# Reordering of the differential-attention tail of each mixer turn on the tensor, scalar and vector engines

A Trainium2 kernel in raw Bass, reviewed for correctness before it was run.

## The reference

~~~python
import math
import jax, jax.numpy as jnp
from jax import lax
import numpy as np
D_MODEL = 1024
BATCH = 1
SEQ = 512
DEPTH = 2
SB_HEADS = 8
SB_HEAD_DIM = 64
SB_WIDTH = SB_HEADS * SB_HEAD_DIM
DIFF_HEADS = 4
DIFF_QK_DIM = 64
DIFF_V_DIM = 2 * DIFF_QK_DIM
DIFF_QK_WIDTH = DIFF_HEADS * 2 * DIFF_QK_DIM
DIFF_V_WIDTH = DIFF_HEADS * DIFF_V_DIM
ROPE_THETA = 500000.0
ROT_DIM = DIFF_QK_DIM // 4
Q_BLOCK = 128
IN_COLS = 3 * SB_WIDTH + 2 * DIFF_QK_WIDTH + DIFF_V_WIDTH + 2 * D_MODEL
PEER_HEADS = 8
PEER_N_KEYS = 128
PEER_N_EXPERTS = PEER_N_KEYS * PEER_N_KEYS
PEER_TOPK = 16
PEER_QUERY_DIM = 256
PEER_HALF_DIM = PEER_QUERY_DIM // 2
PEER_CHUNK = 128
NORM_EPS = 1e-6
kernel_name = "hybrid_sb_diffattn_peer_adaln"
def rmsnorm(x, g):
    xf = x.astype(jnp.float32)
    y = xf * lax.rsqrt(jnp.mean(xf * xf, axis=-1, keepdims=True) + NORM_EPS)
    return (y * g.astype(jnp.float32)).astype(x.dtype)
def rope_tables(seq_len):
    pos = jnp.arange(seq_len, dtype=jnp.float32)
    inv_freq = 1.0 / (ROPE_THETA ** (jnp.arange(0, ROT_DIM, 2, dtype=jnp.float32) / ROT_DIM))
    ang = pos[:, None] * inv_freq[None, :]
    return jnp.cos(ang), jnp.sin(ang)
def partial_rope(t, cos, sin):
    tf = t.astype(jnp.float32)
    half = ROT_DIM // 2
    t1 = tf[..., :half]
    t2 = tf[..., half:ROT_DIM]
    rot = jnp.concatenate([t1 * cos - t2 * sin, t2 * cos + t1 * sin], axis=-1)
    return jnp.concatenate([rot, tf[..., ROT_DIM:]], axis=-1).astype(t.dtype)
def stick_breaking_attention(q, k, v):
    B, H, S, d = q.shape
    nb = S // Q_BLOCK
    qb = q.reshape(B, H, nb, Q_BLOCK, d).transpose(2, 0, 1, 3, 4)
    kf = k.astype(jnp.float32)
    vf = v.astype(jnp.float32)
    key_pos = jnp.arange(S)
    scale = 1.0 / math.sqrt(d)
    def block(args):
        qi, i = args
        z = jnp.einsum('bhqd,bhkd->bhqk', qi.astype(jnp.float32), kf) * scale
        q_pos = i * Q_BLOCK + jnp.arange(Q_BLOCK)
        mask = key_pos[None, :] < q_pos[:, None]
        log_fail = jnp.where(mask, jax.nn.log_sigmoid(-z), 0.0)
        after = lax.cumsum(log_fail, axis=3, reverse=True) - log_fail
        w = jnp.where(mask, jnp.exp(jax.nn.log_sigmoid(z) + after), 0.0)
        return jnp.einsum('bhqk,bhkd->bhqd', w, vf)
    out = lax.map(block, (qb, jnp.arange(nb)))
    return out.transpose(1, 2, 0, 3, 4).reshape(B, H, S, d).astype(v.dtype)
def diff_attention(q, k, v, lam):
    B, H, _, S, d = q.shape
    dv = v.shape[-1]
    nb = S // Q_BLOCK
    qb = q.reshape(B, H, 2, nb, Q_BLOCK, d).transpose(3, 0, 1, 2, 4, 5)
    kf = k.astype(jnp.float32)
    vf = v.astype(jnp.float32)
    key_pos = jnp.arange(S)
    scale = 1.0 / math.sqrt(d)
    def block(args):
        qi, i = args
        s = jnp.einsum('bhcqd,bhckd->bhcqk', qi.astype(jnp.float32), kf) * scale
        q_pos = i * Q_BLOCK + jnp.arange(Q_BLOCK)
        mask = key_pos[None, :] <= q_pos[:, None]
        p = jax.nn.softmax(jnp.where(mask, s, -jnp.inf), axis=-1)
        w = p[:, :, 0] - lam * p[:, :, 1]
        return jnp.einsum('bhqk,bhkd->bhqd', w, vf)
    out = lax.map(block, (qb, jnp.arange(nb)))
    return out.transpose(1, 2, 0, 3, 4).reshape(B, H, S, dv).astype(v.dtype)
def token_mixer(h, w_in, gate_b, lam_params, subln_g, w_b_sb, w_b_diff, w_out, cos, sin, lam_init):
    B, S, _ = h.shape
    proj = h @ w_in
    sizes = [SB_WIDTH, SB_WIDTH, SB_WIDTH, DIFF_QK_WIDTH, DIFF_QK_WIDTH, DIFF_V_WIDTH, D_MODEL]
    splits = [int(s) for s in np.cumsum(sizes)]
    sb_q, sb_k, sb_v, d_q, d_k, d_v, g_sb_pre, g_diff_pre = jnp.split(proj, splits, axis=-1)
    def heads(t, n, d):
        return t.reshape(B, S, n, d).transpose(0, 2, 1, 3)
    y_sb = stick_breaking_attention(heads(sb_q, SB_HEADS, SB_HEAD_DIM),
                                    heads(sb_k, SB_HEADS, SB_HEAD_DIM),
                                    heads(sb_v, SB_HEADS, SB_HEAD_DIM))
    y_sb = y_sb.transpose(0, 2, 1, 3).reshape(B, S, SB_WIDTH)
    dq = d_q.reshape(B, S, DIFF_HEADS, 2, DIFF_QK_DIM).transpose(0, 2, 3, 1, 4)
    dk = d_k.reshape(B, S, DIFF_HEADS, 2, DIFF_QK_DIM).transpose(0, 2, 3, 1, 4)
    dq = partial_rope(dq, cos, sin)
    dk = partial_rope(dk, cos, sin)
    lp = lam_params.astype(jnp.float32)
    lam = jnp.exp(jnp.sum(lp[0] * lp[1])) - jnp.exp(jnp.sum(lp[2] * lp[3])) + lam_init
    y_diff = diff_attention(dq, dk, heads(d_v, DIFF_HEADS, DIFF_V_DIM), lam)
    y_diff = rmsnorm(y_diff, subln_g) * (1.0 - lam_init)
    y_diff = y_diff.transpose(0, 2, 1, 3).reshape(B, S, DIFF_V_WIDTH)
    g_sb = jax.nn.sigmoid(g_sb_pre + gate_b[:D_MODEL])
    g_diff = jax.nn.sigmoid(g_diff_pre + gate_b[D_MODEL:])
    merged = g_sb * (y_sb @ w_b_sb) + g_diff * (y_diff @ w_b_diff)
    return merged @ w_out
def peer_mixer(h, wq, subkeys, u, v):
    B, S, D = h.shape
    q = (h @ wq).astype(jnp.float32).reshape(B, S, PEER_HEADS, 2, PEER_HALF_DIM)
    scores = jnp.einsum('bshcd,hcnd->bshcn', q, subkeys.astype(jnp.float32))
    s_top, i_top = lax.top_k(scores, PEER_TOPK)
    cand = s_top[..., 0, :, None] + s_top[..., 1, None, :]
    cand_idx = i_top[..., 0, :, None] * PEER_N_KEYS + i_top[..., 1, None, :]
    cand = cand.reshape(B, S, PEER_HEADS, PEER_TOPK * PEER_TOPK)
    cand_idx = cand_idx.reshape(B, S, PEER_HEADS, PEER_TOPK * PEER_TOPK)
    best, pos = lax.top_k(cand, PEER_TOPK)
    expert_idx = jnp.take_along_axis(cand_idx, pos, axis=-1)
    gates = jax.nn.softmax(best, axis=-1)
    T = B * S
    E = PEER_HEADS * PEER_TOPK
    nc = T // PEER_CHUNK
    hc = h.reshape(nc, PEER_CHUNK, D)
    ic = expert_idx.reshape(nc, PEER_CHUNK, E)
    gc = gates.reshape(nc, PEER_CHUNK, E)
    def chunk(args):
        hh, ii, gg = args
        u_sel = jnp.take(u, ii, axis=0)
        a = jnp.einsum('cd,ced->ce', hh.astype(jnp.float32), u_sel.astype(jnp.float32))
        act = jax.nn.gelu(a, approximate=False) * gg
        v_sel = jnp.take(v, ii, axis=0)
        return jnp.einsum('ce,ced->cd', act, v_sel.astype(jnp.float32))
    out = lax.map(chunk, (hc, ic, gc))
    return out.reshape(B, S, D).astype(h.dtype)
def setup_inputs(seed: int = 0) -> dict:
    key = jax.random.key(seed)
    ks = jax.random.split(key, 20)
    f32 = jnp.float32
    D = D_MODEL
    nrm = lambda k, shape, s: jax.random.normal(k, shape, f32) * s
    return {
        "x": nrm(ks[0], (BATCH, SEQ, D), 1.0),
        "c": nrm(ks[1], (BATCH, D), 1.0),
        "norm1_g": 1.0 + nrm(ks[2], (DEPTH, D), 0.02),
        "norm2_g": 1.0 + nrm(ks[3], (DEPTH, D), 0.02),
        "ada_w": nrm(ks[4], (DEPTH, D, 6 * D), 0.5 * D ** -0.5),
        "ada_b": nrm(ks[5], (DEPTH, 6 * D), 0.02),
        "w_in": nrm(ks[6], (DEPTH, D, IN_COLS), D ** -0.5),
        "gate_b": nrm(ks[7], (DEPTH, 2 * D), 0.02),
        "diff_lambda": nrm(ks[8], (DEPTH, 4, DIFF_QK_DIM), 0.1),
        "diff_subln_g": 1.0 + nrm(ks[9], (DEPTH, DIFF_V_DIM), 0.02),
        "w_branch_sb": nrm(ks[10], (DEPTH, SB_WIDTH, D), SB_WIDTH ** -0.5),
        "w_branch_diff": nrm(ks[11], (DEPTH, DIFF_V_WIDTH, D), DIFF_V_WIDTH ** -0.5),
        "w_out": nrm(ks[12], (DEPTH, D, D), D ** -0.5),
        "peer_wq": nrm(ks[13], (DEPTH, D, PEER_HEADS * PEER_QUERY_DIM), D ** -0.5),
        "peer_subkeys": nrm(ks[14], (DEPTH, PEER_HEADS, 2, PEER_N_KEYS, PEER_HALF_DIM), PEER_HALF_DIM ** -0.5),
        "peer_u": nrm(ks[15], (DEPTH, PEER_N_EXPERTS, D), D ** -0.5),
        "peer_v": nrm(ks[16], (DEPTH, PEER_N_EXPERTS, D), 1.0),
        "final_g": 1.0 + nrm(ks[17], (D,), 0.02),
    }
def reference(x, c, norm1_g, norm2_g, ada_w, ada_b, w_in, gate_b, diff_lambda, diff_subln_g,
              w_branch_sb, w_branch_diff, w_out, peer_wq, peer_subkeys, peer_u, peer_v, final_g):
    S = x.shape[1]
    cos, sin = rope_tables(S)
    c_act = jax.nn.silu(c)
    for i in range(DEPTH):
        lam_init = 0.8 - 0.6 * math.exp(-0.3 * i)
        mod = c_act @ ada_w[i] + ada_b[i]
        shift1, scale1, gate1, shift2, scale2, gate2 = jnp.split(mod[:, None, :], 6, axis=-1)
        h = rmsnorm(x, norm1_g[i]) * (1.0 + scale1) + shift1
        y = token_mixer(h, w_in[i], gate_b[i], diff_lambda[i], diff_subln_g[i],
                        w_branch_sb[i], w_branch_diff[i], w_out[i], cos, sin, lam_init)
        x = x + (gate1 * y).astype(x.dtype)
        h = rmsnorm(x, norm2_g[i]) * (1.0 + scale2) + shift2
        y = peer_mixer(h, peer_wq[i], peer_subkeys[i], peer_u[i], peer_v[i])
        x = x + (gate2 * y).astype(x.dtype)
    return rmsnorm(x, final_g)
_drawn_inputs = setup_inputs
def setup_inputs(seed=0):
    import zlib
    import numpy as np
    out = dict(_drawn_inputs(seed))
    spreads = {}
    factors = {'gate_b': 4.031, 'diff_subln_g': 3.279, 'final_g': 2.872}
    for name, (base, spread) in spreads.items():
        noise = np.random.default_rng([zlib.crc32(name.encode()), seed]).standard_normal(out[name].shape)
        drawn = base * np.exp(spread * noise) if base else spread * noise
        out[name] = __import__('jax').numpy.asarray(drawn.astype(out[name].dtype))
    for name, factor in factors.items():
        out[name] = (out[name] * factor).astype(out[name].dtype)
    return out
~~~

## The kernel before

This version passed the check below.

Parts that the change does not touch are left out, as marked.

~~~python
import math
from contextlib import ExitStack
import numpy as np
import concourse.bass as bass
from concourse import mybir
F32 = mybir.dt.float32
U32 = mybir.dt.uint32
ALU = mybir.AluOpType
ACT = mybir.ActivationFunctionType
AX = mybir.AxisListType
P = 128
D = 1024
KD = D // P
SEQ = 512
CH = SEQ // P
DEPTH = 2
HD = 64
TURNS = 4
MT = D // P
N_KEYS = 128
N_EXPERTS = N_KEYS * N_KEYS
HEADS = 8
TOPK = 16
EPS = 1e-6
ROT = 16
ROPE_THETA = 500000.0
SCALE = 1.0 / math.sqrt(HD)
MOD_BLOCKS = 6 * D // 512
FIRST_BLOCKS = 4
TURN_BLOCKS = MOD_BLOCKS // TURNS
GATE1, SHIFT2, GAIN2, GATE2, SHIFT1, GAIN1 = range(6)
RING = 8
GCH = 2
UNITS = HEADS * GCH
ROWS = 2 * TOPK
DT0 = GCH * P
ND = CH - GCH
NT = ND * P
TILES = N_KEYS
HALF = TILES // 2
STREAM = 4
STREAMED = 2 * TILES
BATCH = 8
P_ACT = 3
NB = NT // BATCH
BLOCKS = 4
G_START = 302
G_BANK = [6, 4]
KEPT = 4
ENDS = [0, 8, 16, 24, 32, 40, 44, 48]
HEAD_ROWS = 21
G_ROW = 175
G_END = 192
KEEP0 = 16 * 23
KEEP1 = 16 * 27
LOWEST = -3.0e38
KEY = 256.0
LAM_INIT = [0.8 - 0.6 * math.exp(-0.3 * i) for i in range(DEPTH)]
IDENT, NEG_UPPER, NEG_ONES, STRICT, NEG_MASK, ROPE_PERM = range(6)
N_CONST = 6
Y_BANK = [6, 0, 6, 0]
OUT_BANK = [0, 2, 4, 0]
TR_BANK = [[4, 6, 0, 2], [0, 2, 4, 2]]
A_WQKV = 0
A_SOFT = 6144
A_W = 7168
A_QKV = 8192
A_L = 12288
A_P = 16384
A_WT = 18432
A_YN = 19456
A_ROPE = 19712
A_YSB = 20736
A_YD = 22784
A_MERGED = 24832
A_SIG = 28928
A_WOUT = 8192
A_MW = 0
A_ADAW = 24832
A_ACC = 28928
A_BIAS = 30464
A_RING = 0
A_QW = 20736
A_QST = 23040
A_OUT_TMP = 24064
A_ACT = 8192
A_SC0 = 24576
A_STREAM = 24832
A_H2 = 28928
A_Q1 = 30976
A_APART = 32512
A_TOPK = 33024
A_ADAW2 = 32256
ARENA = 34304
def build(nc, io, out):
    with ExitStack() as ctx:
        def sb(name, shape, dt=F32):
            return ctx.enter_context(nc.sbuf_tensor(name, shape, dt))
        def sem(name):
            return ctx.enter_context(nc.semaphore(name))
        ps = ctx.enter_context(nc.psum_tensor("ps", [P, 8, 512], F32))
# ... lines 102 to 149 left out
        L = part(A_L, 2, CH, SEQ)
# ... lines 151 to 217 left out
        x_dram = nc.dram_tensor("x_scratch", (P, CH, D), F32, kind="Internal").ap()
        gate_dram = nc.dram_tensor("gate_scratch", (P, NB, BATCH * HALF), F32, kind="Internal").ap()
        mod_dram = nc.dram_tensor("mod_scratch", (P, 2, D), F32, kind="Internal").ap()
        S = {n: sem(n) for n in (
# ... lines 222 to 241 left out
        def C(n):
            return const[:, n, :]
        def qcols(kb):
            return SEQ - P * kb
        block = ctx.enter_context(nc.Block())
        @block.sync
        def _(sp):
# ... lines 249 to 277 left out
            for l in range(DEPTH):
# ... lines 279 to 288 left out
                for g in (1, 0, 2):
                    sp.wait_ge(proj[g], l * TURNS + 1)
                    sp.dma_start(w_qkv[:, g], io["w_qkv"][bass.ds(l * TURNS * 6 + g, 1)]
                                 .rearrange("a p k n -> p (a k) n")).then_inc(w_in[g], 16)
                sp.wait_ge(S["layer_done"], l + 1)
                sp.wait_ge(S["pe_acc"], FIRST_BLOCKS)
                sp.wait_ge(S["zeros_done"], l + 2)
                for t in range(TURNS):
# ... lines 297 to 303 left out
                    def load_w(g):
                        sp.wait_ge(proj[g], i + 1)
                        park()
                        sp.dma_start(w_qkv[:, g], io["w_qkv"][bass.ds(i * 6 + g, 1)]
                                     .rearrange("a p k n -> p (a k) n")).then_inc(w_in[g], 16)
                    for b in range(3):
                        if t > 0:
# ... lines 311 to 318 left out
                load_g(l, 1)
                sp.wait_ge(proj[5], TURNS * l + TURNS + 1)
                park()
                with sp.Fori(0, MT // 2) as m2:
# ... lines 323 to 423 left out
        def _(pe):
# ... lines 425 to 435 left out
            def mod_block(n, slot):
                pe.wait_ge(S["acc_done"], 2 * n + 2)
                pe.wait_ge(S["mod_evac"], n)
                pe.matmul(ps[:, 6, :], ones[:, :], mod_acc[:, slot, :], start=True, stop=True).then_inc(S["mod_mm"], 1)
            def transposes(l, which, ch, h):
                n = l * 2 * CH + which * CH + ch
# ... lines 442 to 465 left out
            def first_scores(l):
                for c in range(2):
                    pe.wait_ge(S["qst0_ev"], 2 * l + c + 1)
                    pe.matmul(ps[:, 6 + c, 0:P], q_st[:, c, 0:P], q_w[:, c, KD, :],
                              start=True, stop=True).then_inc(S["sc0_done"], 1)
            def project(i, g, bank):
                pe.wait_ge(w_in[g], 16 * i + 16)
                for k in range(KD):
                    last = pe.matmul(ps[:, bank, :], w_qkv[:, g, k, :], hT[:, k, :], start=(k == 0), stop=(k == KD - 1))
                last.then_inc(proj[g], 1)
            def query(l, head, c):
                n = (l * HEADS + head) * 2 + c
# ... lines 478 to 535 left out
            def value_tiles(l, half):
# ... lines 537 to 550 left out
                if half == 1:
                    for c in range(ND):
                        for e in range(HALF - STREAM, HALF):
# ... lines 554 to 561 left out
                            elif e == HALF - 1:
                                last.then_inc(S["v_done"], 1)
            def project_v(g, bank, chunks):
                for c in chunks:
                    for k in range(KD):
                        last = pe.matmul(ps[:, bank, c * P:(c + 1) * P], hT[:, k, c * P:(c + 1) * P],
                                         w_qkv[:, g, k, :], start=(k == 0), stop=(k == KD - 1))
                return last
            def key_products(i, ks):
                for k in ks:
                    last = pe.matmul(ps[:, 1, :], w_qkv[:, 1, k, :], hT[:, k, :], start=(k == 0), stop=(k == KD - 1))
                return last
            def mix(i, last_turn):
                pe.wait_ge(S["dq_ready"], i + 1)
                project(i, 0, 0)
                n0 = FIRST_BLOCKS + TURN_BLOCKS * i
                pe.wait_ge(w_in[2], 16 * i + 16)
                pe.wait_ge(S["yd_ev"], i + 1)
                project_v(2, 7, range(CH)).then_inc(proj[2], 1)
                mod_block(n0, 0)
                def project_half(g, bank, ks):
                    for k in ks:
                        last = pe.matmul(ps[:, bank, :], w_qkv[:, g, k, :], hT[:, k, :], start=(k == 0), stop=(k == KD - 1))
                    return last
                def logits(p):
                    kb = CH - 1 - p
                    if p == 0:
                        pe.wait_ge(S["q_ev"], i + 1)
                        pe.wait_ge(S["k_ev"], i + 1)
                        pe.wait_ge(S["p_exp"], 8 * i + 1)
                    elif p == 1:
                        pe.wait_ge(S["wt_ev"], CH * i + 1)
                    else:
                        pe.wait_ge(S["w_exp"], 8 * i + 2 * p - 2)
                    for h in range(2):
                        r = slice(HD * h, HD * h + HD)
                        pe.matmul(ps[:, 2 + 2 * (p % 2) + h, 0:qcols(kb)], sb_k[r, kb * P:(kb + 1) * P],
                                  sb_q[r, kb * P:SEQ], start=True, stop=True).then_inc(S["z_done"], 1)
                def sums(p):
                    kb = CH - 1 - p
                    for h in range(2):
                        bank = 2 + 2 * (p % 2) + h
                        pe.wait_ge(S["L_done"], 8 * i + 2 * p + h + 1)
                        last = pe.matmul(ps[:, bank, 0:qcols(kb)], C(NEG_UPPER), L[:, h, kb, 0:qcols(kb)],
                                         start=False, stop=(kb == CH - 1), skip_group_check=True)
                        if p >= 2:
                            pe.wait_ge(S["T_done"], 4 * i + 2 * p + h - 3)
                        if p >= 1:
                            last = pe.matmul(ps[:, bank, P:qcols(kb)], C(NEG_ONES), L[:, h, kb + 1, 0:qcols(kb + 1)],
                                             start=False, stop=True, skip_group_check=True)
                        last.then_inc(S["b_done"], 1)
                def values(p):
                    kb = CH - 1 - p
                    if p == 0:
                        pe.wait_ge(S["v_ev"], i + 1)
                        pe.wait_ge(S["mod_evac"], n0 + TURN_BLOCKS)
                    pe.wait_ge(S["w_masked"], 8 * i + 2 * p + 2)
                    for h in range(2):
                        pe.matmul(ps[HD * h:HD * h + HD, 6, kb * P:SEQ], sb_v[:, kb * P + HD * h:kb * P + HD * h + HD],
                                  w_att[2 * (p % 2) + h][:, 0:qcols(kb)], start=(kb == CH - 1), stop=(kb == 0),
                                  skip_group_check=True).then_inc(S["pv_done"], 1)
                logits(0)
                logits(1)
                project(i, 3, 0)
                mod_block(n0 + 1, 1)
                sums(0)
                pe.wait_ge(w_in[4], 16 * i + 16)
                project_half(4, 1, range(0, 4))
                logits(2)
                project_half(4, 1, range(4, KD)).then_inc(proj[4], 1)
                sums(1)
                mod_block(n0 + 2, 2)
                pe.wait_ge(S["dqraw_ev"], i + 1)
                pe.matmul(ps[:, 0, :], C(ROPE_PERM), dq_raw, start=True, stop=True).then_inc(S["rope_mm"], 1)
                values(0)
                logits(3)
                pe.wait_ge(w_in[5], 16 * i + 16)
                project_v(5, 7, [0])
                sums(2)
                pe.wait_ge(S["dkraw_ev"], i + 1)
                pe.matmul(ps[:, 1, :], C(ROPE_PERM), dk_raw, start=True, stop=True).then_inc(S["rope_mm"], 1)
                values(1)
                project_v(5, 7, [1]).then_inc(S["dv_mm"], 1)
                sums(3)
                values(2)
                values(3)
                pe.wait_ge(S["dq_ready"], i + 2)
                pe.wait_ge(S["dk_ready"], i + 2)
                for step in range(CH + 3):
                    if step < CH:
                        for c in range(2):
                            v = 2 * step + c
                            if v >= 2:
                                pe.wait_ge(S["p_exp"], 8 * i + v)
                            r = slice(HD * c, HD * c + HD)
                            pe.matmul(ps[:, 2 + c, 0:(step + 1) * P], dq[r, step * P:(step + 1) * P],
                                      dk[r, 0:(step + 1) * P], start=True, stop=True).then_inc(S["s_done"], 1)
                    if step == 0:
                        pe.wait_ge(S["dv_ev"], 2 * i + 1)
                        project_v(5, 7, [2])
                    if step == 1:
                        project_v(5, 7, [3]).then_inc(proj[5], 1)
                    if 2 <= step < CH + 1 and not last_turn:
                        if step == 2:
                            pe.wait_ge(w_in[1], 16 * i + 32)
                        key_products(i + 1, [2 * step - 4])
                    if 1 <= step <= CH:
                        q = step - 1
                        pe.wait_ge(S["dw_done"], CH * i + q + 1)
                        if q < 2:
                            pe.wait_ge(S["w_exp"], 8 * i + 8)
                        else:
                            pe.wait_ge(S["wt_ev"], CH * i + q)
                        for kb in range(q + 1):
                            last = pe.transpose(ps[:, 4 + q % 2, kb * P:(kb + 1) * P],
                                                prob[:, 2 * (q % 2), kb * P:(kb + 1) * P], C(IDENT))
                        last.then_inc(S["wt_done"], 1)
                    if 2 <= step < CH + 1 and not last_turn:
                        key_products(i + 1, [2 * step - 3])
                    if step == CH + 1 and not last_turn:
                        key_products(i + 1, [6])
                    if 2 <= step <= CH + 1:
                        q = step - 2
                        pe.wait_ge(S["wt_ev"], CH * i + q + 2)
                        if q == 0:
                            pe.wait_ge(S["ysb_ev"], i + 1)
                            pe.wait_ge(S["dv_ev"], 2 * i + 1)
                        if q == 2:
                            pe.wait_ge(S["dv_ev"], 2 * i + 2)
                        for kb in range(q + 1):
                            last = pe.matmul(ps[:, Y_BANK[q], q * P:(q + 1) * P], w_t[:, q % 2, kb * P:(kb + 1) * P],
                                             d_v[:, kb * P:(kb + 1) * P], start=(kb == 0), stop=(kb == q))
                        last.then_inc(S["y_done"], 1)
                    if step == CH + 1 and not last_turn:
                        key_products(i + 1, [7]).then_inc(proj[1], 1)
                    if step >= 3:
                        q = step - 3
                        pe.wait_ge(S["yn_done"], CH * i + q + 1)
                        if q == 0:
                            pe.wait_ge(S["dv_ev"], 2 * i + 2)
                        pe.transpose(ps[:, 7, q * P:(q + 1) * P], y_n[:, q % 2, :], C(IDENT)).then_inc(S["yt_done"], 1)
            pe.wait_ge(S["c_act_done"], 1)
            pe.wait_ge(S["bias_in"], 16)
            for n in range(FIRST_BLOCKS):
                bank, at = 5 + n % 2, 2 * n + 1
                pe.wait_ge(ada_in[at % 3], 16 * (at // 3) + 16)
                if n >= 2:
                    pe.wait_ge(S["mod_evac"], n - 1)
                pe.matmul(ps[:, bank, 256:512], ones[:, :], bias_first[:, n, 256:512], start=True, stop=False)
                for k in range(KD):
                    last = pe.matmul(ps[:, bank, 256:512], h_row[:, k * P:(k + 1) * P], ada_w[at % 3][:, k, :],
                                     start=False, stop=(k == KD - 1))
                last.then_inc(S["pe_acc"], 1)
                pe.wait_ge(S["acc_done"], 2 * n + 2)
                pe.matmul(ps[:, bank, 0:256], ones[:, :], mod_acc[:, n % TURN_BLOCKS, 0:256],
                          start=True, stop=True).then_inc(S["mod_mm"], 1)
            pe.wait_ge(S["const_in"], 4 * 16)
            pe.matmul(ps[:, 7, 0:P], ones[:, :], C(STRICT), start=True, stop=True).then_inc(S["iota_mm"], 1)
            for l in range(DEPTH):
                for ch in range(CH):
                    transposes(l, 0, ch, h1)
                pe.wait_ge(S["hT_ev"], 4 * CH * l + 2 * CH)
                park()
                project(l * TURNS, 1, 1)
                with pe.Fori(0, TURNS - 1) as t:
                    mix(l * TURNS + t, False)
                mix(l * TURNS + TURNS - 1, True)
                pe.wait_ge(S["yd_ev"], TURNS * l + TURNS + 1)
                park()
# ... lines 731 to 776 left out
        def _(act):
            def park():
                act.sem_inc(S["parked_act"], 1)
            def start_root(dst, total, n):
                act.drain()
                act.activation(dst, total, ACT.Ln, scale=1.0 / n, bias=eps[:, :])
                act.drain()
                return act.activation(dst, dst, ACT.Exp, scale=-0.5)
            act.sem_inc(S["p_exp"], 1)
            act.sem_inc(S["wt_ev"], 1)
            act.sem_inc(S["yd_ev"], 1)
# ... lines 788 to 816 left out
            def norm2(l):
                for ch in range(CH):
# ... lines 819 to 821 left out
                    if ch == 1:
                        for c in range(2):
                            act.wait_ge(S["sc0_done"], 2 * l + c + 1)
                            act.copy(sc0[:, c, :], ps[:, 6 + c, 0:P]).then_inc(S["sc0_ev"], 1)
                    if ch < 2:
                        hT_out(l, 1, ch)
                    if ch == 0:
                        for c in range(2):
                            act.wait_ge(S["query0_done"], 2 * l + c + 1)
                            act.copy(q_st[:, c, 0:P], ps[:, 6 + c, 0:P]).then_inc(S["qst0_ev"], 1)
                hT_out(l, 1, 2)
                hT_out(l, 1, 3)
            def stage_query(l, head, c):
                n = (l * HEADS + head) * 2 + c
                act.wait_ge(S["query_done"], n + 1)
                act.wait_ge(S["sc_done"], n + 1)
                act.copy(q_st[:, c, :], ps[:, c, :]).then_inc(S["qst_ev"], 1)
            def stage_scores(l, head):
                if head == 0:
# ... lines 841 to 854 left out
            def gates(l, j):
                act.wait_ge(S["topk_done"], UNITS * l + j + 1)
                act.activation(gexp[:, j % 2, :], best[:, j % 2, :], ACT.Exp, bias=nbest[:, j % 2:j % 2 + 1],
                               accum_out=gsum[:, j % 2:j % 2 + 1]).then_inc(S["gate_exp"], 1)
            def gates_t(l, i):
                act.wait_ge(S["td_done"], HEADS * ND * l + 4 * i + 4)
                act.activation(gexp_t, less_t[:, i % 2, :, :], ACT.Exp).then_inc(S["exp_t_done"], 1)
            def gelu_dots(l, j):
                act.wait_ge(S["dots_done"], UNITS * l + j + 1)
                act.activation(gel[:, j % 2, :], dots[:, j % 2, :], ACT.Gelu).then_inc(S["gelu_done"], 1)
            def picks_out(l):
                for c in range(ND):
                    of = slice(c * P, (c + 1) * P)
                    act.wait_ge(S["pt_done"], ND * l + c + 1)
                    act.mul(pqgT[:, 0:2, of], ps[:, 6 + c, 0:2 * P].rearrange("p (a n) -> p a n", a=2), KEY)
                    act.copy(pqgT[:, 2, of], ps[:, 6 + c, 2 * P:3 * P]).then_inc(S["pq_ev"], 1)
                    act.mul(pqgT[:, 3, of], ps[:, 6 + c, 2 * P:3 * P], -1.0)
                act.drain()
# ... lines 873 to 898 left out
            def u_out(l, half, tile):
# ... lines 900 to 902 left out
                for h in range(2):
                    act.wait_ge(S["ut_done"], 2 * n + h + 1)
                    act.copy(u_turned[:, tile % 2, h * 512:(h + 1) * 512], ps[:, 4 + h, :]).then_inc(S["ut_ev"], 1)
            def act_tile(l, half, tile):
                if tile + 1 < HALF:
# ... lines 908 to 910 left out
            def channel_mix(l):
                for hd in range(HEADS):
# ... lines 913 to 915 left out
                    if hd == 0:
                        u_out(l, 0, 0)
                    if hd % 2 == 0 and hd > 0:
                        gates_t(l, hd // 2 - 1)
                    if hd in (1, 2, 4, 5, 7):
# ... lines 921 to 943 left out
            def mix(i, t):
                act.wait_ge(proj[0], i + 2)
                act.mul(sb_q, ps[:, 0, :], SCALE).then_inc(S["q_ev"], 1)
                n0 = FIRST_BLOCKS + TURN_BLOCKS * i
                act.wait_ge(proj[2], i + 2)
                act.copy(sb_v, ps[:, 7, :]).then_inc(S["v_ev"], 1)
                mod_evac(n0, TURN_BLOCKS * t)
                def soften(p):
# ... lines 952 to 958 left out
                    for h in range(2):
                        act.activation(soft[:, h, 0:n], soft[:, h, 0:n], ACT.Exp, scale=-1.0)
                    act.drain()
                    for h in range(2):
                        act.activation(soft[:, h, 0:n], soft[:, h, 0:n], ACT.Ln, bias=1.0).then_inc(S["ln_done"], 1)
                def weigh(p):
                    n = qcols(CH - 1 - p)
                    for h in range(2):
                        act.wait_ge(S["b_done"], 8 * i + 2 * p + h + 1)
                        act.wait_ge(S["pv_done"], 8 * i + 2 * p + h + 1)
                        act.activation(w_att[2 * (p % 2) + h][:, 0:n], ps[:, 2 + 2 * (p % 2) + h, 0:n],
                                       ACT.Exp).then_inc(S["w_exp"], 1)
                soften(0)
                soften(1)
                act.wait_ge(proj[3], i + 2)
                act.mul(dq_raw, ps[:, 0, :], SCALE).then_inc(S["dqraw_ev"], 1)
                mod_evac(n0 + 1, TURN_BLOCKS * t + 1)
                weigh(0)
                soften(2)
                act.wait_ge(proj[4], i + 2)
                act.copy(dk_raw, ps[:, 1, :]).then_inc(S["dkraw_ev"], 1)
                weigh(1)
                mod_evac(n0 + 2, TURN_BLOCKS * t + 2)
                soften(3)
                weigh(2)
                weigh(3)
                act.wait_ge(S["dv_mm"], i + 1)
                act.copy(d_v[:, 0:2 * P], ps[:, 7, 0:2 * P]).then_inc(S["dv_ev"], 1)
                for step in range(CH + 2):
                    if step == 2:
                        act.wait_ge(proj[5], i + 2)
                        act.copy(d_v[:, 2 * P:SEQ], ps[:, 7, 2 * P:SEQ]).then_inc(S["dv_ev"], 1)
                    if step < CH:
                        for c in range(2):
                            v = 2 * step + c
                            n = (step + 1) * P
                            act.wait_ge(S["max_done"], 8 * i + v + 1)
                            if step >= 2:
                                act.wait_ge(S["wt_done"], CH * i + step - 1)
                            act.activation(prob[:, 2 * (step % 2) + c, 0:n], ps[:, 2 + c, 0:n], ACT.Exp,
                                           bias=nmax[:, v:v + 1], accum_out=zsum[:, v:v + 1]).then_inc(S["p_exp"], 1)
                    if 1 <= step <= CH:
                        q = step - 1
                        act.wait_ge(S["wt_done"], CH * i + q + 1)
                        act.wait_ge(S["y_done"], CH * i + q + 1)
                        act.copy(w_t[:, q % 2, 0:(q + 1) * P], ps[:, 4 + q % 2, 0:(q + 1) * P]).then_inc(S["wt_ev"], 1)
                    if step >= 2:
                        q = step - 2
                        act.wait_ge(S["y_done"], CH * i + q + 3)
                        act.activation(junk_y, ps[:, Y_BANK[q], q * P:(q + 1) * P], ACT.Square,
                                       accum_out=yss[:, q:q + 1])
                        start_root(yroot0[:, q:q + 1], yss[:, q:q + 1], P).then_inc(S["y_sq"], 1)
                act.wait_ge(S["yt_done"], CH * i + CH)
                park()
                act.copy(y_d[:, bass.ds(t, 1), :].rearrange("p a n -> p (a n)"), ps[:, 7, :]).then_inc(S["yd_ev"], 1)
            act.preload_act_table_set("natural_log_exp_and_others")
            for n in range(FIRST_BLOCKS):
                act.wait_ge(S["mod_mm"], n + 1)
                at = (MOD_BLOCKS - FIRST_BLOCKS + n) * 512
                act.copy(mod[:, :, :].rearrange("p a d -> p (a d)")[:, at:at + 512],
                         ps[:, 5 + n % 2, :]).then_inc(S["mod_evac"], 1)
            act.wait_ge(S["iota_mm"], 1)
            act.copy(iota[:, :], ps[:, 7, 0:P]).then_inc(S["iota_ev"], 1)
            act.wait_ge(S["const_in"], 4 * 16)
            act.wait_ge(S["x_in"], 16)
            for l in range(DEPTH):
                act.preload_act_table_set("natural_log_exp_and_others")
                norm1(l)
                act.wait_ge(S["lam_summed"], l + 1)
                act.activation(lam_exp[:, :], lam_sum[:, :], ACT.Exp).then_inc(S["lam_exped"], 1)
                with act.Fori(0, TURNS) as t:
                    mix(l * TURNS + t, t)
                with act.Fori(0, MT // 2) as m2:
                    for s in range(2):
                        m = l * MT + m2 * 2 + s
                        act.wait_ge(S["merged_done"], m + 1)
                        for b in range(2):
                            act.wait_ge(m_mm[s], 4 * (l * (MT // 2) + m2) + b + 5)
                            park()
                            act.activation(sig[:, s, b, :], ps[:, 4 * s + b, :], ACT.Sigmoid,
                                           bias=gate_b[:, bass.ds(b * MT + m2 * 2 + s, 1)]).then_inc(S["sig_done"], 1)
                act.preload_act_table_set("natural_log_exp_and_others")
                norm2(l)
# ... lines 1042 to 1048 left out
        def _(pool):
            def park():
                pool.sem_inc(S["parked_pool"], 1)
            for l in range(DEPTH):
                with pool.Fori(0, TURNS) as t:
                    i = l * TURNS + t
                    for u in range(2 * CH):
                        pool.wait_ge(S["w_exp"], 8 * i + u + 1)
                        park()
                        pool.affine_select(out=w_att[u % 4][:, 0:P], in_=w_att[u % 4][:, 0:P], compare_op=ALU.is_gt,
                                           fill=0.0, base=0, pattern=[[1, P]], channel_multiplier=-1
                                           ).then_inc(S["w_masked"], 1)
                def read_kept(r, half):
                    slot = r % KEPT
                    pool.wait_ge(S["kept_used"], 2 * NB * l + NB * half + r + 1)
                    park()
                    if half == 0 and r < KEPT:
                        pool.wait_ge(kept_out[slot], 16 * (NB // KEPT) * l + 16 * (NB // KEPT))
                        park()
# ... lines 1068 to 1088 left out
        def _(dve):
# ... lines 1090 to 1104 left out
            dve.tensor_copy(h_row[:, :].rearrange("p (k m) -> p k m", k=KD),
                            c_act[:, :].unsqueeze(2).broadcast_to([P, KD, P])).then_inc(S["c_act_done"], 1)
            def mod_acc_block(turn, b, slot, bias):
                for half in range(2):
                    at = 2 * b + half
                    dve.wait_ge(ada_in[at % 3], 16 * (2 * turn + at // 3) + 16)
                    cols = slice(half * 256, half * 256 + 256)
                    acc = mod_acc[:, slot, cols]
                    for k in range(KD):
                        last = dve.scalar_tensor_tensor(acc, ada_w[at % 3][:, k, :], c_act[:, k:k + 1],
                                                        bias[:, cols] if k == 0 else acc, ALU.mult, ALU.add)
                        if k < KD - 1:
                            dve.drain()
# ... lines 1118 to 1130 left out
            def norm_gain(l, which):
                gain = mod[:, GAIN2 if which else GAIN1, :]
                dve.wait_ge(S["g_in"], 32 * l + 16 * which + 16)
                dve.wait_ge(S["mod_evac"], l * MOD_BLOCKS + (MOD_BLOCKS if which else 0) + FIRST_BLOCKS)
                dve.scalar_tensor_tensor(gain, gain, 1.0, g_row[:, :], ALU.add, ALU.mult).then_inc(S["norm_gain"], 1)
            def norm_rows(ch, which, h):
                shift, gain = (mod[:, SHIFT2, :], mod[:, GAIN2, :]) if which else (mod[:, SHIFT1, :], mod[:, GAIN1, :])
                dve.scalar_tensor_tensor(h[:, ch, :], x[:, ch, :], rstd[:, ch:ch + 1], gain, ALU.mult, ALU.mult)
                dve.drain()
                dve.tensor_tensor(h[:, ch, :], h[:, ch, :], shift, ALU.add).then_inc(S["norm_h"], 1)
            def rope(i, which, raw, dst, bank, done):
                if which:
                    dve.wait_ge(S["dkraw_ev"], i + 1)
                else:
                    dve.wait_ge(S["dqraw_ev"], i + 1)
                dve.tensor_tensor(rope_tmp[:, 0, :], raw, cos_t, ALU.mult)
# ... lines 1147 to 1151 left out
            def mix(i, t):
                dve.wait_ge(S["bias_in"], 16 * i + 32)
                for b in range(TURN_BLOCKS - 1):
                    mod_acc_block(i, FIRST_BLOCKS + b, b, bias0[:, b, :])
                    if b == 0:
                        dve.wait_ge(proj[1], i + 2)
                        dve.tensor_copy(sb_k, ps[:, 1, :]).then_inc(S["k_ev"], 1)
                for p in range(CH):
                    kb = CH - 1 - p
                    n = qcols(kb)
                    for h in range(2):
                        dve.wait_ge(S["ln_done"], 8 * i + 2 * p + h + 1)
                        dve.scalar_tensor_tensor(L[:, h, kb, 0:n], ps[:, 2 + 2 * (p % 2) + h, 0:n], 0.0, soft[:, h, 0:n],
                                                 ALU.max, ALU.add)
                    dve.drain()
                    for h in range(2):
                        dve.tensor_tensor(L[:, h, kb, 0:P], L[:, h, kb, 0:P], C(STRICT), ALU.mult).then_inc(S["L_done"], 1)
                    dve.drain()
                    if p == 0:
                        mod_acc_block(i, FIRST_BLOCKS + 2, 2, bias0[:, 2, :])
                    if p >= 2:
                        for h in range(2):
                            dve.wait_ge(S["b_done"], 8 * i + 2 * p + h - 1)
                            dve.tensor_tensor(L[:, h, kb + 1, P:qcols(kb + 1)], L[:, h, kb + 1, P:qcols(kb + 1)],
                                              L[:, h, kb + 2, 0:qcols(kb + 2)], ALU.add).then_inc(S["T_done"], 1)
                    if p == 2:
                        rope(i, 0, dq_raw, dq, 0, "dq_ready")
                rope(i, 1, dk_raw, dk, 1, "dk_ready")
                dve.wait_ge(S["pv_done"], 8 * i + 8 + 4)
                dve.tensor_copy(y_sb[:, bass.ds(t, 1), :].rearrange("p a n -> p (a n)"), ps[:, 6, :]).then_inc(S["ysb_ev"], 1)
                for step in range(CH + 3):
                    if step < CH:
                        for c in range(2):
                            v = 2 * step + c
                            dve.wait_ge(S["s_done"], 8 * i + v + 1)
                            dve.tensor_tensor(ps[:, 2 + c, step * P:(step + 1) * P], ps[:, 2 + c, step * P:(step + 1) * P],
                                              C(NEG_MASK), ALU.add)
                            dve.drain()
                            dve.tensor_reduce(nmax[:, v:v + 1], ps[:, 2 + c, 0:(step + 1) * P], AX.X, ALU.max,
                                              negate=True).then_inc(S["max_done"], 1)
                    if 1 <= step <= CH:
                        q = step - 1
                        n = (q + 1) * P
                        p0, p1 = prob[:, 2 * (q % 2), 0:n], prob[:, 2 * (q % 2) + 1, 0:n]
                        dve.wait_ge(S["p_exp"], 8 * i + 2 * q + 3)
                        dve.reciprocal(rz[:, 2 * q:2 * q + 2], zsum[:, 2 * q:2 * q + 2])
                        dve.drain()
                        dve.tensor_scalar(p1, p1, rz[:, 2 * q + 1:2 * q + 2], neg_lam[:, 0:1], ALU.mult, ALU.mult)
                        dve.drain()
                        dve.scalar_tensor_tensor(p0, p0, rz[:, 2 * q:2 * q + 1], p1, ALU.mult, ALU.add).then_inc(S["dw_done"], 1)
                        dve.drain()
                    if step >= 3:
                        q = step - 3
                        dve.wait_ge(S["y_sq"], CH * i + q + 1)
                        inv_root_mean(yr[:, q:q + 1], yroot0[:, q:q + 1], yss[:, q:q + 1], P)
                        if q >= 2:
                            dve.wait_ge(S["yt_done"], CH * i + q - 1)
                        dve.scalar_tensor_tensor(y_n[:, q % 2, :], ps[:, Y_BANK[q], q * P:(q + 1) * P], yr[:, q:q + 1], g_sub[:, :],
                                                 ALU.mult, ALU.mult).then_inc(S["yn_done"], 1)
            def top8(vals, idxs, src, work):
                n = len(src)
                for c in range(n):
                    dve.max(vals[c][:, 0:8], src[c])
                dve.drain()
                for c in range(n):
                    dve.max_index(idxs[c][:, 0:8], vals[c][:, 0:8], src[c])
                    dve.match_replace(work[c], vals[c][:, 0:8], src[c], LOWEST)
                dve.drain()
                for c in range(n):
# ... lines 1221 to 1239 left out
            def read_picks(dst):
# ... lines 1241 to 1243 left out
                dve.drain()
                dve.tensor_reduce(dst, both, AX.X, ALU.min, apply_absolute_value=True)
                dve.drain()
            def pick_rows(l, j):
# ... lines 1248 to 1253 left out
            def topk(l, j):
                par = j % 2
                top_keys(sc0 if j == 0 else gsc[:, par, j // 2, :, :])
                top_sums(best[:, par, :])
                split_picks()
# ... lines 1259 to 1371 left out
            def next_norm(l, ch):
                if l < DEPTH:
                    if ch == 0:
                        norm_gain(l, 0)
                        dve.wait_ge(S["st_used"], TILES * (l - 1) + HALF + 32 + STREAM) if l > 0 else None
                    dve.wait_ge(S["sq_done"], CH * l + ch + 1)
                    inv_root_mean(rstd[:, ch:ch + 1], root0[:, ch:ch + 1], ss[:, ch:ch + 1], D)
# ... lines 1379 to 1497 left out
def lay_out(a):
    L = DEPTH
# ... lines 1500 to 1525 left out
def kernel(**inputs):
# ... lines 1527 to 1532 left out
    for name, a in laid.items():
        a = np.ascontiguousarray(a)
        arrays[f"in_{name}_dram"] = a
        io[name] = nc.dram_tensor(f"in_{name}_dram", a.shape, mybir.dt.from_np(a.dtype), kind="ExternalInput").ap()
    out = nc.dram_tensor("out_dram", (1, SEQ, D), F32, kind="ExternalOutput").ap()
# ... lines 1538 to 1541 left out
~~~

## The change

The stepped software pipeline of the differential attention is unrolled into named pieces: `pair_logits`, `turn_weights`, `pair_values`, `turn_y`, `next_key` on TensorE and `pair_exp`, `weights_out`, `pair_square` on ScalarE. The pieces are then issued in a hand-chosen order. Logits and the weight transposes of query block 3 come earlier, the next turn's key products fill the gaps, and the norm and transposes of the outputs move to the end. VectorE finishes the weights of query blocks 2 and 3 together, so that the last value products start sooner.

~~~diff
--- before.py
+++ after.py
@@ -646,61 +646,77 @@
                 values(2)
                 values(3)
                 pe.wait_ge(S["dq_ready"], i + 2)
                 pe.wait_ge(S["dk_ready"], i + 2)
-                for step in range(CH + 3):
-                    if step < CH:
-                        for c in range(2):
-                            v = 2 * step + c
-                            if v >= 2:
-                                pe.wait_ge(S["p_exp"], 8 * i + v)
-                            r = slice(HD * c, HD * c + HD)
-                            pe.matmul(ps[:, 2 + c, 0:(step + 1) * P], dq[r, step * P:(step + 1) * P],
-                                      dk[r, 0:(step + 1) * P], start=True, stop=True).then_inc(S["s_done"], 1)
-                    if step == 0:
+                def pair_logits(step):
+                    for c in range(2):
+                        v = 2 * step + c
+                        if v >= 2:
+                            pe.wait_ge(S["p_exp"], 8 * i + v)
+                        r = slice(HD * c, HD * c + HD)
+                        pe.matmul(ps[:, 2 + c, 0:(step + 1) * P], dq[r, step * P:(step + 1) * P],
+                                  dk[r, 0:(step + 1) * P], start=True, stop=True).then_inc(S["s_done"], 1)
+                def turn_weights(q):
+                    pe.wait_ge(S["dw_done"], CH * i + q + 1)
+                    if q < 2:
+                        pe.wait_ge(S["w_exp"], 8 * i + 8)
+                    else:
+                        pe.wait_ge(S["wt_ev"], CH * i + q)
+                    for kb in range(q + 1):
+                        last = pe.transpose(ps[:, 4 + q % 2, kb * P:(kb + 1) * P],
+                                            prob[:, 2 * (q % 2), kb * P:(kb + 1) * P], C(IDENT))
+                    last.then_inc(S["wt_done"], 1)
+                def pair_values(q):
+                    pe.wait_ge(S["wt_ev"], CH * i + q + 2)
+                    if q == 0:
+                        pe.wait_ge(S["ysb_ev"], i + 1)
                         pe.wait_ge(S["dv_ev"], 2 * i + 1)
-                        project_v(5, 7, [2])
-                    if step == 1:
-                        project_v(5, 7, [3]).then_inc(proj[5], 1)
-                    if 2 <= step < CH + 1 and not last_turn:
-                        if step == 2:
-                            pe.wait_ge(w_in[1], 16 * i + 32)
-                        key_products(i + 1, [2 * step - 4])
-                    if 1 <= step <= CH:
-                        q = step - 1
-                        pe.wait_ge(S["dw_done"], CH * i + q + 1)
-                        if q < 2:
-                            pe.wait_ge(S["w_exp"], 8 * i + 8)
-                        else:
-                            pe.wait_ge(S["wt_ev"], CH * i + q)
-                        for kb in range(q + 1):
-                            last = pe.transpose(ps[:, 4 + q % 2, kb * P:(kb + 1) * P],
-                                                prob[:, 2 * (q % 2), kb * P:(kb + 1) * P], C(IDENT))
-                        last.then_inc(S["wt_done"], 1)
-                    if 2 <= step < CH + 1 and not last_turn:
-                        key_products(i + 1, [2 * step - 3])
-                    if step == CH + 1 and not last_turn:
-                        key_products(i + 1, [6])
-                    if 2 <= step <= CH + 1:
-                        q = step - 2
-                        pe.wait_ge(S["wt_ev"], CH * i + q + 2)
-                        if q == 0:
-                            pe.wait_ge(S["ysb_ev"], i + 1)
-                            pe.wait_ge(S["dv_ev"], 2 * i + 1)
-                        if q == 2:
-                            pe.wait_ge(S["dv_ev"], 2 * i + 2)
-                        for kb in range(q + 1):
-                            last = pe.matmul(ps[:, Y_BANK[q], q * P:(q + 1) * P], w_t[:, q % 2, kb * P:(kb + 1) * P],
-                                             d_v[:, kb * P:(kb + 1) * P], start=(kb == 0), stop=(kb == q))
-                        last.then_inc(S["y_done"], 1)
-                    if step == CH + 1 and not last_turn:
-                        key_products(i + 1, [7]).then_inc(proj[1], 1)
-                    if step >= 3:
-                        q = step - 3
-                        pe.wait_ge(S["yn_done"], CH * i + q + 1)
-                        if q == 0:
-                            pe.wait_ge(S["dv_ev"], 2 * i + 2)
-                        pe.transpose(ps[:, 7, q * P:(q + 1) * P], y_n[:, q % 2, :], C(IDENT)).then_inc(S["yt_done"], 1)
+                    if q == 2:
+                        pe.wait_ge(S["dv_ev"], 2 * i + 2)
+                    for kb in range(q + 1):
+                        last = pe.matmul(ps[:, Y_BANK[q], q * P:(q + 1) * P], w_t[:, q % 2, kb * P:(kb + 1) * P],
+                                         d_v[:, kb * P:(kb + 1) * P], start=(kb == 0), stop=(kb == q))
+                    last.then_inc(S["y_done"], 1)
+                def turn_y(q):
+                    pe.wait_ge(S["yn_done"], CH * i + q + 1)
+                    if q == 0:
+                        pe.wait_ge(S["dv_ev"], 2 * i + 2)
+                    pe.transpose(ps[:, 7, q * P:(q + 1) * P], y_n[:, q % 2, :], C(IDENT)).then_inc(S["yt_done"], 1)
+                def next_key(k):
+                    if last_turn:
+                        return
+                    if k == 0:
+                        pe.wait_ge(w_in[1], 16 * i + 32)
+                    last = key_products(i + 1, [k])
+                    if k == KD - 1:
+                        last.then_inc(proj[1], 1)
+                pair_logits(0)
+                pe.wait_ge(S["dv_ev"], 2 * i + 1)
+                project_v(5, 7, [2])
+                pair_logits(1)
+                project_v(5, 7, [3]).then_inc(proj[5], 1)
+                pair_logits(2)
+                turn_weights(0)
+                next_key(0)
+                next_key(1)
+                pair_logits(3)
+                turn_weights(1)
+                next_key(2)
+                pair_values(0)
+                next_key(3)
+                turn_weights(2)
+                next_key(4)
+                pair_values(1)
+                turn_weights(3)
+                next_key(5)
+                pair_values(2)
+                pair_values(3)
+                turn_y(0)
+                next_key(6)
+                turn_y(1)
+                next_key(7)
+                turn_y(2)
+                turn_y(3)
             pe.wait_ge(S["c_act_done"], 1)
             pe.wait_ge(S["bias_in"], 16)
             for n in range(FIRST_BLOCKS):
                 bank, at = 5 + n % 2, 2 * n + 1
@@ -983,32 +999,42 @@
                 weigh(2)
                 weigh(3)
                 act.wait_ge(S["dv_mm"], i + 1)
                 act.copy(d_v[:, 0:2 * P], ps[:, 7, 0:2 * P]).then_inc(S["dv_ev"], 1)
-                for step in range(CH + 2):
-                    if step == 2:
-                        act.wait_ge(proj[5], i + 2)
-                        act.copy(d_v[:, 2 * P:SEQ], ps[:, 7, 2 * P:SEQ]).then_inc(S["dv_ev"], 1)
-                    if step < CH:
-                        for c in range(2):
-                            v = 2 * step + c
-                            n = (step + 1) * P
-                            act.wait_ge(S["max_done"], 8 * i + v + 1)
-                            if step >= 2:
-                                act.wait_ge(S["wt_done"], CH * i + step - 1)
-                            act.activation(prob[:, 2 * (step % 2) + c, 0:n], ps[:, 2 + c, 0:n], ACT.Exp,
-                                           bias=nmax[:, v:v + 1], accum_out=zsum[:, v:v + 1]).then_inc(S["p_exp"], 1)
-                    if 1 <= step <= CH:
-                        q = step - 1
-                        act.wait_ge(S["wt_done"], CH * i + q + 1)
-                        act.wait_ge(S["y_done"], CH * i + q + 1)
-                        act.copy(w_t[:, q % 2, 0:(q + 1) * P], ps[:, 4 + q % 2, 0:(q + 1) * P]).then_inc(S["wt_ev"], 1)
+                def pair_exp(step, c):
+                    v = 2 * step + c
+                    n = (step + 1) * P
+                    act.wait_ge(S["max_done"], 8 * i + v + 1)
                     if step >= 2:
-                        q = step - 2
-                        act.wait_ge(S["y_done"], CH * i + q + 3)
-                        act.activation(junk_y, ps[:, Y_BANK[q], q * P:(q + 1) * P], ACT.Square,
-                                       accum_out=yss[:, q:q + 1])
-                        start_root(yroot0[:, q:q + 1], yss[:, q:q + 1], P).then_inc(S["y_sq"], 1)
+                        act.wait_ge(S["wt_done"], CH * i + step - 1)
+                    act.activation(prob[:, 2 * (step % 2) + c, 0:n], ps[:, 2 + c, 0:n], ACT.Exp,
+                                   bias=nmax[:, v:v + 1], accum_out=zsum[:, v:v + 1]).then_inc(S["p_exp"], 1)
+                def weights_out(q):
+                    act.wait_ge(S["wt_done"], CH * i + q + 1)
+                    act.wait_ge(S["y_done"], CH * i + q + 1)
+                    act.copy(w_t[:, q % 2, 0:(q + 1) * P], ps[:, 4 + q % 2, 0:(q + 1) * P]).then_inc(S["wt_ev"], 1)
+                def pair_square(q):
+                    act.wait_ge(S["y_done"], CH * i + q + 3)
+                    act.activation(junk_y, ps[:, Y_BANK[q], q * P:(q + 1) * P], ACT.Square,
+                                   accum_out=yss[:, q:q + 1])
+                    start_root(yroot0[:, q:q + 1], yss[:, q:q + 1], P).then_inc(S["y_sq"], 1)
+                for step in range(2):
+                    for c in range(2):
+                        pair_exp(step, c)
+                act.wait_ge(proj[5], i + 2)
+                act.copy(d_v[:, 2 * P:SEQ], ps[:, 7, 2 * P:SEQ]).then_inc(S["dv_ev"], 1)
+                weights_out(0)
+                pair_exp(2, 0)
+                pair_exp(2, 1)
+                pair_exp(3, 0)
+                weights_out(1)
+                pair_exp(3, 1)
+                pair_square(0)
+                weights_out(2)
+                weights_out(3)
+                pair_square(1)
+                pair_square(2)
+                pair_square(3)
                 act.wait_ge(S["yt_done"], CH * i + CH)
                 park()
                 act.copy(y_d[:, bass.ds(t, 1), :].rearrange("p a n -> p (a n)"), ps[:, 7, :]).then_inc(S["yd_ev"], 1)
             act.preload_act_table_set("natural_log_exp_and_others")
@@ -1188,10 +1214,9 @@
                                               C(NEG_MASK), ALU.add)
                             dve.drain()
                             dve.tensor_reduce(nmax[:, v:v + 1], ps[:, 2 + c, 0:(step + 1) * P], AX.X, ALU.max,
                                               negate=True).then_inc(S["max_done"], 1)
-                    if 1 <= step <= CH:
-                        q = step - 1
+                    for q in ([], [0], [1], [2, 3], [], [], [])[step]:
                         n = (q + 1) * P
                         p0, p1 = prob[:, 2 * (q % 2), 0:n], prob[:, 2 * (q % 2) + 1, 0:n]
                         dve.wait_ge(S["p_exp"], 8 * i + 2 * q + 3)
                         dve.reciprocal(rz[:, 2 * q:2 * q + 2], zsum[:, 2 * q:2 * q + 2])
~~~

## The check

The check is the build for the chip, then a run in the instruction-level simulator with its race detector on. The run must end, and the outputs must be finite and agree with the reference within bounds. The ways it can end:

A. it passes
B. a data race: two accesses to the same memory (SBUF, PSUM or DRAM) that nothing orders, a PSUM bank conflict among them
C. a semaphore race: a wait that different increments can meet, or an increment or clear that is not ordered with a wait and can change what the wait sees
D. deadlock or hang: instructions wait on each other for ever, whether the build finds the cycle, the simulator stops, or the run times out
E. NaN or inf turns up in an output or on the way
F. wrong values: finite, but they differ from the reference by more than the check allows
G. a read of memory that was never written or still holds another tile's data, or an access out of bounds
H. the build refuses the kernel: no space, an operand or instruction that the hardware rules do not allow, or a check of the builder such as low-precision accumulation
I. the chip stops the program with an error

## The review, before the run

**Semaphore offsets.** `p_exp` and `wt_ev` start at 1. The waits imply that `y_done` starts at 2. So `wt_ev >= CH*i+q+2` means `weights_out(q)` is done, and `y_done >= CH*i+q+3` means `pair_values(q)` is done. Increments per turn are unchanged: 8 `s_done`, 8 `p_exp`, and 4 each of `wt_done`, `wt_ev`, `y_done`, `y_sq`, `yn_done` and `yt_done`. `proj[1]` and `proj[5]` still rise once, and `proj[1]` not on the last turn.

**Deadlock.** The tightest chain is `pair_exp(3, 0)`.
- It needs `turn_weights(1)`, which follows `pair_logits(3)`. That needs only exps 4 and 5, which ScalarE has already issued.
- `dw(1)` is in VectorE step 2, before it waits on logits 6 and 7.
- `weights_out(3)` needs `pair_values(1)` and `dw(3)`; `dw(3)` needs exp 7, which comes earlier on ScalarE.
- `yn(2)` needs `turn_y(0)`, and nothing before `turn_y(0)` on TensorE waits for `yn(2)`.
- `next_key(0)` waits for `w_in[1]` behind the same TensorE work as before.

No cycle is found.

**SBUF reuse.**
- `prob` slots are guarded by `wt_done >= CH*i+step-1`, and by VectorE's own order for the second map.
- `w_t` slots are guarded by `y_done >= CH*i+q+1`, which is `pair_values(q-2)`.
- `y_n` slots are guarded by `yt_done`.
- `d_v` is guarded by `dv_ev`.

All hold. The VectorE list has seven entries for seven steps.

**PSUM banks 1 to 5 and 7.**
- Logit banks 2 and 3 wait on `p_exp`.
- Banks 4 and 5 wait on `wt_ev >= CH*i+q`.
- Bank 1 belongs to the key products after `dk_ready`.
- Bank 7 waits on `dv_ev`.

These are safe.

**PSUM banks 6 and 0 deserve the least trust.** `Y_BANK = [6, 0, 6, 0]`, so outputs 0 and 2 share bank 6, and outputs 1 and 3 share bank 0, in different columns on all 128 partitions. The Trainium skill's PSUM page says two engines must not touch one bank and quadrant at once, even at different columns. The kernel follows this elsewhere: `project_v(5, 7, [2])` waits for `dv_ev` although its columns are disjoint from the copy.

In the old order TensorE ran `turn_y(0)` before `pair_values(2)` and `turn_y(1)` before `pair_values(3)`. The `yn_done` wait inside `turn_y` proved that VectorE had finished reading the bank. ScalarE ran square 1 before `weights_out(3)`, so the `wt_ev` wait covered that read too.

The new order loses these edges:
- `pair_values(2)` writes bank 6 after waiting for `wt_ev >= CH*i+4`. Square 0 precedes `weights_out(2)`, so ScalarE is covered. VectorE reads `ps[:, Y_BANK[0], ...]` for `yn(0)` only after `dw(2)` and `dw(3)`. TensorE passes `turn_weights(3)` as soon as `dw(3)` is done, and nothing orders `yn(0)` before its write.
- `pair_values(3)` writes bank 0 after `wt_ev >= CH*i+5`, which is `weights_out(3)`. ScalarE's next instruction is `pair_square(1)`, reading bank 0 columns 128:256. VectorE's `yn(1)` reads the same columns later still. Neither is ordered with the write to columns 384:512.
- `pair_square(2)` on ScalarE can also read bank 6 beside `yn(0)` on VectorE.

`turn_y(0)` and `turn_y(1)` now come after both writes, too late to help. On the last turn `next_key` returns at once, so the gap is smallest there.

**Values.** The columns are disjoint. No accumulation is open in a bank when the later `start=True` clears its bits, so without bank tracking the numbers would be right. That is the only way it passes.

A 15%, B 78%, C 2%, D 2%, E 0.5%, F 1%, G 0.5%, H 0.5%, I 0.5%.

Forecast: B

## The result

The version failed with a data race.

~~~text
PsumBankConflict: PSUM bank conflict (core 0): DVE READ(ps) and the earlier PE WRITE(ps) both use PSUM bank 6, partitions 0-31, and nothing orders them: the earlier instruction is PE instruction #234 and engine DVE is only synchronized with PE instructions through #219. Two engines may not access one 2048-byte PSUM bank within the same 32-partition quadrant at the same time, reads included and whether or not their bytes overlap (here partitions 0-127 on PE and 0-127 on DVE): the bank is one single-ported RAM per partition and the hardware does not arbitrate. On trn2 the NEFF runs to completion and NRT reports TRAINIUM_NC_ERROR_TYPE_PSUM_COLLISION (NRT_EXEC_COMPLETED_WITH_ERR, code 1004), a colliding read can return corrupted data and a colliding Activation or DVE write is mostly dropped; measured for every pairing of a PE write, an Activation read or write and a DVE read or write in one block, clean across quadrants and across banks. Order the two with a semaphore wait, or put them on different banks. (neuron-cc's scheduler fences such pairs, in a pass concourse does not run; Tile serializes the accesses to each PSUM bank.)
Prior Instruction I-2834 :  PE Matmult out=[dt.float32@ps_set+3328:[[4096, 128], [1, 128]]] in=[dt.float32@arena_set+12032:[[34304, 128], [1, 128]], dt.float32@arena_set+18688:[[34304, 128], [1, 128]]] start_tensor_calc=False stop_tensor_calc=True tile_size=(128, 128) tile_position=(0, 0)  update:S[y_done]++1
Current Instruction I-21228 : DVE TensorScalarPtr out=[dt.float32@arena_set+19456:[[34304, 128], [1, 128]]] in=[dt.float32@ps_set+3072:[[4096, 128], [1, 128]], dt.float32@yr_set:[[4, 128], [1, 1]], dt.float32@g_sub_set:[[128, 128], [1, 128]]] op0=AluOpType.mult reverse0=False op1=AluOpType.mult reverse1=False apply_transpose=False is_tensor_scalar_addr=False is_scalar_tensor_tensor=True is_tensor_tensor_scan=False negate_second_output=False  update:S[yn_done]++1
~~~

## The repair

A later version passed the same check. Against the failing version:

~~~diff
--- before.py
+++ after.py
@@ -52,19 +52,19 @@
 G_ROW = 175
 G_END = 192
 KEEP0 = 16 * 23
 KEEP1 = 16 * 27
 LOWEST = -3.0e38
 KEY = 256.0
 LAM_INIT = [0.8 - 0.6 * math.exp(-0.3 * i) for i in range(DEPTH)]
 IDENT, NEG_UPPER, NEG_ONES, STRICT, NEG_MASK, ROPE_PERM = range(6)
 N_CONST = 6
-Y_BANK = [6, 0, 6, 0]
+Y_BANK = [6, 0, 2, 3]
 OUT_BANK = [0, 2, 4, 0]
 TR_BANK = [[4, 6, 0, 2], [0, 2, 4, 2]]
 A_WQKV = 0
 A_SOFT = 6144
 A_W = 7168
 A_QKV = 8192
 A_L = 12288
 A_P = 16384
 A_WT = 18432
~~~

## Why

**What collided.** The message names two instructions.
- The TensorE write goes to `ps_set+3328`. That is 6·512 + 256, so bank 6 from column 256, which is query block 2. Its operand at `arena_set+18688` is `A_WT` + 256, which is slot 0, `kb` = 2. It is therefore the closing matmul of `pair_values(2)`, and it raises `y_done`.
- The VectorE read is `ps_set+3072`, bank 6 column 0, written to `arena_set+19456` = `A_YN` and raising `yn_done`. It is the normalisation of query block 0, which the review calls `yn(0)`.

Both use bank 6 because `Y_BANK = [6, 0, 6, 0]`. The columns differ, but a bank may be touched by only one engine per quadrant at a time.

**Why nothing orders them.** Before the change two edges put `yn(0)` ahead of `pair_values(2)`.
- On TensorE, `turn_y(0)` (old step 3) preceded `pair_values(2)` (old step 4). It waits `pe.wait_ge(S["yn_done"], CH * i + q + 1)`.
- On VectorE, `yn(0)` (step 3) preceded the weights of block 3 (step 4). TensorE waited for those in `dw_done` before `pair_values(2)`.

The change removes both. `turn_y(0)` now follows `pair_values(2)` and `pair_values(3)`. The list `([], [0], [1], [2, 3], [], [], [])[step]` makes VectorE finish blocks 2 and 3 before `yn(0)`. Once `dw(3)` is signalled, TensorE may run `turn_weights(3)` and, after `weights_out(2)`, `pair_values(2)`. VectorE may meanwhile be reading bank 6.

In the other direction `yn(0)` waits for `y_sq`. That carries `pair_square(0)`, whose `y_done` wait reaches only `pair_values(0)`.

The numbers agree if only matmuls and transposes are counted. Going back from #234, `pair_values(2)` takes 3, `next_key(5)` 1, `turn_weights(3)` 4, `pair_values(1)` 2, `next_key(4)` 1, `turn_weights(2)` 3 and `next_key(3)` 1. That is 15 in all, so #219 is the matmul of `pair_values(0)`. Without the three key products the distance would be 12, so on this count the report is not from a last turn.

**The repair.** The one changed line, `Y_BANK = [6, 0, 2, 3]`, removes the fault. Blocks 2 and 3 now write banks 2 and 3, and no longer share banks 6 and 0 with blocks 0 and 1. It adds no wait. It is a cure and does not merely silence the check, because the two accesses no longer share a bank.

The new banks are free at that point.
- They hold the pair logits. `dw(3)` waits for `p_exp` at 8i + 9, which means all eight exponentials of the turn are done. `turn_weights(3)` waits for `dw(3)` and precedes `pair_values(2)`.
- Except after a layer's last turn, the next writer is `logits(0)` of the following turn. It comes after `turn_y(3)` on TensorE, which waits for the last `yn_done`, and that follows the squares. After a last turn TensorE first waits for `yd_ev`, which follows all four output transposes.

The same line parts `pair_values(3)` from the reads of block 1 in bank 0. It also parts `pair_square(2)` from `yn(0)` in bank 6. By the code both pairs were unordered too.

**Not settled.** The message reports one conflict and does not show those other two pairs. The trip is not shown either. Moving `turn_y(0)` and `turn_y(1)` back ahead of the two value products would restore the TensorE edge for the VectorE reads, but it was not run and would give up part of the new order.

## On a chip

Yes, it can do harm whenever the two accesses overlap in time. By the Trainium skill's PSUM page, a TensorE write and a VectorE read in one bank and quadrant are not arbitrated even at disjoint columns: the run ends with status 1004 and the read can return wrong data. Whether they overlap in a given run is not shown.

## The review in hindsight

The review was right. The step that decided it was to map outputs to banks by `Y_BANK = [6, 0, 6, 0]`, and then ask what the old position of `turn_y` had proved. It found that "nothing orders `yn(0)` before its write", which is the reported pair, bank and direction.

There is a small omission. It treated the lost `yn_done` wait as the cover for the VectorE read. It did not say that the old VectorE order was a second cover: block 3's weights used to come after `yn(0)`, and the list `[2, 3]` reversed that.

It also wrote "On the last turn `next_key` returns at once, so the gap is smallest there". By instruction count that is true, 12 against 15, but the order is missing on every turn, and the instruction distance of 15 fits a turn in which the key products are issued.

## What to carry to other kernels

When pieces of a software pipeline are issued in a new order, list for each moved wait what else it protected: a wait placed for one buffer may also keep a later write off a PSUM bank. Check PSUM by bank and quadrant, not by columns alone, with every reader on every engine, and check the order inside each engine's own queue as well. If the overlap is wanted, giving the later write a bank whose last readers are already waited for can remove this conflict without a new wait; then check every earlier access to the new bank, its next writer, and any accumulation still open in it.
